# A change to a kernel

A Trainium2 kernel in Tile. Each change is traced through the code before it is run; then its result is given, and at the end why.

## The inputs

From the reference program:

~~~python
D_MODEL = 1024
BATCH = 1
SEQ = 256
DEPTH = 2
N_MEM = 256
HEAD_DIM = 64
ROPE_THETA = 500000.0
ROPE_FRACTION = 4
RMS_EPS = 1e-6
NEG_INF = -1e30
TINY = 1e-20
DSA_HEADS = 8
DSA_IDX_HEADS = 8
DSA_IDX_DIM = 32
DSA_TOPK = 256
DSA_QBLOCK = 128
MOBA_HEADS = 8
MOBA_BLOCK = 256
MOBA_TOPK = 3
MOBA_QBLOCK = 32
NSA_HEADS = 16
NSA_GROUPS = 4
NSA_CMP_LEN = 32
NSA_CMP_STRIDE = 16
NSA_SEL_LEN = 64
NSA_SEL_TOPK = 16
NSA_WINDOW = 512
NSA_QBLOCK = 32
NSA_FORCE = 1e4
MEM_HEADS = 4
MEM_HEAD_DIM = 128
D_FF = ((8 * D_MODEL + 3 * 256 - 1) // (3 * 256)) * 256
AB_SIZES = (DSA_HEADS * HEAD_DIM, HEAD_DIM, HEAD_DIM, DSA_IDX_HEADS * DSA_IDX_DIM, DSA_IDX_DIM, DSA_IDX_HEADS, MOBA_HEADS * HEAD_DIM, MOBA_HEADS * HEAD_DIM, MOBA_HEADS * HEAD_DIM)
AB_WIDTH = sum(AB_SIZES)
AB_MIX_WIDTH = (DSA_HEADS + MOBA_HEADS) * HEAD_DIM
C_SIZES = (NSA_HEADS * HEAD_DIM,) + (NSA_GROUPS * HEAD_DIM,) * 6 + (NSA_HEADS * 3,)
C_WIDTH = sum(C_SIZES)
C_MIX_WIDTH = NSA_HEADS * HEAD_DIM
~~~

The reference program's inputs, by name, type and shape:

~~~text
x: float32 [1, 256, 1024]
mem: float32 [1, 256, 1024]
positions: int32 [1, 256]
norm_mix: float32 [2, 1024]
norm_mem: float32 [2, 1024]
norm_mem_src: float32 [2, 1024]
norm_ffn: float32 [2, 1024]
ab_w_in: float32 [1, 1024, 2472]
ab_w_out: float32 [1, 1024, 1024]
dsa_q_norm: float32 [1, 64]
dsa_k_norm: float32 [1, 64]
moba_q_norm: float32 [1, 64]
moba_k_norm: float32 [1, 64]
nsa_w_in: float32 [1, 1024, 2608]
nsa_w_out: float32 [1, 1024, 1024]
nsa_q_norm: float32 [1, 64]
nsa_kcmp_norm: float32 [1, 64]
nsa_ksel_norm: float32 [1, 64]
nsa_kwin_norm: float32 [1, 64]
nsa_cmp_pos_k: float32 [1, 32, 64]
nsa_cmp_pos_v: float32 [1, 32, 64]
nsa_cmp_w1_k: float32 [1, 2048, 64]
nsa_cmp_w2_k: float32 [1, 64, 64]
nsa_cmp_w1_v: float32 [1, 2048, 64]
nsa_cmp_w2_v: float32 [1, 64, 64]
mem_w_q: float32 [2, 1024, 512]
mem_w_kv: float32 [2, 1024, 1024]
mem_w_o: float32 [2, 512, 1024]
mem_q_norm: float32 [2, 128]
mem_k_norm: float32 [2, 128]
ffn_w_in: float32 [2, 1024, 5632]
ffn_w_out: float32 [2, 2816, 1024]
~~~

## The kernel

This version passes the check below. Parts that the changes do not touch are left out, as marked.

~~~python
import math
from contextlib import ExitStack
import concourse.bass as bass
import concourse.tile as tile
from concourse import mybir
from concourse._compat import with_exitstack
F32 = mybir.dt.float32
F32R = mybir.dt.float32r
I32 = mybir.dt.int32
AF = mybir.ActivationFunctionType
OP = mybir.AluOpType
AX = mybir.AxisListType
P = 128
D = 1024
KD = D // P
SEQ = 256
NT = SEQ // P
# ... lines 18 to 25 left out
DSA_TOP = min(256, SEQ // 4)
G, HG = 4, 4
NCMP = (SEQ - 32) // 16 + 1
# ... lines 29 to 48 left out
NSLAB = 23
TAPS = 8
class Op:
# ... lines 52 to 55 left out
    def best(self):
        if self.deps is None:
            self.deps = [self.est.after(e, outs, ins) for e, outs, ins, _, _ in self.ways]
        r = []
        for d, w in zip(self.deps, self.ways):
            t = max(d, self.est.clk[w[0]], self.est.clk["port"] if self.est.locks(w[0], w[1], w[2]) else 0.0)
            r.append((t + w[3], t, w))
        return min(r, key=lambda q: q[0] + (SHY if q[2][0] == "V" else 0.0))
    def issue(self):
        e, outs, ins, cost, f = self.best()[2]
        self.est.issue(e, outs, ins, cost)
# ... lines 67 to 69 left out
class Steps:
# ... lines 71 to 73 left out
    def spawn(self, g, rank=2):
        self.n += 1
        self.new.append([rank, self.n, g, None])
    def go(self, th):
        for r in th[2]:
            th[3] = r
            if isinstance(r, Op):
                self.ops.append(th)
                return
            if not r():
                self.conds.append(th)
                return
    def run(self):
        while True:
# ... lines 88 to 102 left out
            for th in self.ops:
                _, t, w = th[3].best()
                by.setdefault(w[0], []).append((t, th))
            best = None
            for l in by.values():
                t0 = min(t for t, _ in l) + WAIT
                q = min(((th[0]() if callable(th[0]) else th[0], t, th[1], th) for t, th in l if t <= t0), key=lambda q: q[:3])
                if best is None or q[1] < best[1]:
                    best = q
            th = best[3]
            self.est.now = max(self.est.now, th[3].best()[1])
            self.ops.remove(th)
            th[3].issue()
            self.go(th)
class Est:
# ... lines 118 to 123 stand in the diff
    @staticmethod
    def span(ap):
        d = ap.ap
        lo = ap.offset % max(d[0][0], 1)
        return ap.tensor.name, lo, lo + sum(abs(s) * (n - 1) for s, n in d[1:]) + 1
    def when(self, ap, tab, e="", raw=True):
        k, lo, hi = self.span(ap)
        return max([t + HOP.get(g + e, 0.0) * (raw or e != g) for a, b, t, g in tab.get(k, ())
                    if a < hi and lo < b or raw and g == "PE" != e], default=0.0)
    def end(self, ap):
        return max([t + HOP.get(e + "PE", 0.0) for tab in (self.wr, self.rd) for _, _, t, e in tab.get(self.span(ap)[0], ())], default=0.0)
# ... lines 135 to 138 left out
    def note(self, ap, tab, t, e, over=True):
# ... lines 140 to 143 left out
        l.append((lo, hi, t, e))
    def after(self, e, outs, ins):
# ... lines 146 to 148 left out
        for a in outs:
# ... lines 150 to 152 left out
    def locks(e, outs, ins):
        if e == "V":
            big = [a for a in ins if a.shape[1:] != [1] and tuple(a.shape[1:]) != (1,)]
            return len(big) > 1 and not any(bass.MemoryType.PSUM in str(a.space) for a in (*big, *outs))
        return e == "G"
    def issue(self, e, outs, ins, cost):
        lock = self.locks(e, outs, ins)
        t = max(self.clk[e], self.after(e, outs, ins), self.clk["port"] if lock else 0.0)
        if e == "PE":
            w = int(t / 3.413)
            c = cost * (1 if self.busy.get(w - 1, 0.0) > 1.26 else 2)
            n = 1
            for d in outs[0].shape[1:]:
# ... lines 166 to 171 stand in the diff
            self.clk["port"] = t
        for a in ins:
            self.note(a, self.rd, t, e)
        for a in outs:
            self.note(a, self.wr, t, e)
    class Engine:
        def __init__(self, est, n, e):
            self.est, self.n, self.e = est, n, e
        def __getattr__(self, name):
            f = getattr(self.e, name)
            def call(*a, **k):
                aps = [v for v in (*a, *k.values()) if hasattr(v, "tensor")]
                outs, ins = [aps[0]], aps[1:]
                if name == "tensor_tensor_reduce":
                    outs.append(aps[-1])
                    ins = aps[1:-1]
                elif k.get("accum_out") is not None:
                    outs.append(k["accum_out"])
                    ins = [v for v in ins if v is not k["accum_out"]]
                def do():
                    return f(*a, **{q: v() if q in ("start", "stop") and callable(v) else v for q, v in k.items()})
                return Op(self.est, [(self.n, outs, ins, self.cost(name, a, k, outs, ins), do)])
            return call
        def cost(self, name, a, k, outs, ins):
            n = 1
            for d in (ins[0] if name in ("tensor_reduce", "max") else outs[0]).shape[1:]:
                n *= d
            if self.n == "PE":
# ... lines 200 to 208 stand in the diff
            if self.n == "V":
                two = name in ("tensor_copy", "tensor_scalar", "memset") and not any(bass.MemoryType.PSUM in str(v.space) for v in ins)
                ptr = name != "tensor_copy" and any(hasattr(v, "tensor") and len(v.shape) == 2 and v.shape[1] == 1
                                                    for v in (*a[1:], *k.values())) and n > 1
                if name == "reciprocal":
                    return 0.065 + n * 0.0064
                return 0.065 + n / (1920 if two else 960) + 0.065 * ptr
            if name == "tensor_tensor":
                thin = any(s == 0 and m > 1 for v in ins for s, m in v.ap)
                return 0.3 + 0.165 * n if k["op"] == OP.pow else 0.15 + (0.00166 if thin else 0.0021) * n
            return 0.09 + n * 0.001
class Slots:
# ... lines 221 to 227 left out
    def take(self, shape, dt=F32):
        i = min(self.open, key=self.idle)
        self.open.remove(i)
        t = self.pool.tile(shape, dt, name=f"{self.name}{i}", tag=f"{self.name}{i}", bufs=1)
        if i in self.last:
            self.est.follow(self.last[i], t)
        def free():
            self.open.append(i)
            self.last[i] = t
        return t, free
    def get(self, shape, dt=F32):
        yield self.ready
        return self.take(shape, dt)
@with_exitstack
def trunk(ctx: ExitStack, tc: tile.TileContext, I, out):
    nc = tc.nc
    est = Est(nc)
    V, S, T, PO = est.eng["V"], est.eng["S"], est.eng["PE"], est.eng["G"]
    clk = est.clk
    cp = ctx.enter_context(tc.tile_pool(name="const", bufs=1))
    wp = ctx.enter_context(tc.tile_pool(name="weights", bufs=1))
    hp = ctx.enter_context(tc.tile_pool(name="acts", bufs=1))
    tp = ctx.enter_context(tc.tile_pool(name="tmp", bufs=1))
    pp = ctx.enter_context(tc.tile_pool(name="psum", bufs=1, space=bass.MemoryType.PSUM))
# ... lines 252 to 267 left out
    spawn = ck.spawn
    MM, SP, TP, PV = Slots(est, pp, "mm", 2), Slots(est, pp, "sp", 2), Slots(est, pp, "tp", 2), Slots(est, pp, "po", 2)
    SL = Slots(est, hp, "slab", NSLAB)
    T2, T4, SN, PT = Slots(est, tp, "t2", 4), Slots(est, tp, "t4", 2), Slots(est, tp, "sn", 3), Slots(est, tp, "pt", 2)
    RP = Slots(est, tp, "rope", 3)
    GV = Slots(est, tp, "gv", 2)
# ... lines 274 to 276 left out
    def has(k, n=1):
        return lambda: flags.get(k, 0) >= n
    def tiny(n, name="tiny"):
        return tp.tile([P, n], F32, name=name, tag="tiny", bufs=96)
# ... lines 281 to 294 left out
    def plan_block(key, w, col, n, K, base=0):
        plan_at[key] = len(plan)
        for k0 in range(0, K, 2):
            plan.append((w, col, n, base + k0))
    def load(i, lag=2.0):
        if i < len(plan):
            w, col, n, k0 = plan[i]
            raw, free = RW.take([P, 2, 512])
# ... lines 303 to 307 left out
    class Unit:
        def __init__(self, i):
            n = plan[i][2]
            hl, self.free = WS.take([P, 2, 2, 512], F32R)
# ... lines 312 to 316 left out
    def pusher():
        for i in range(len(plan)):
# ... lines 319 to 321 left out
            at[0] = i
            yield move(u.hi, raw[:, :, :n])
            yield V.tensor_tensor(u.lo, raw[:, :, :n], u.hi.bitcast(F32), op=OP.subtract)
            rfree()
            units.append(u)
            load(i + RAWS)
    at = [0]
# ... lines 329 to 335 stand in the diff
    for L in range(2):
# ... lines 337 to 343 stand in the diff
        plan_block((L, "mv"), I["mem_w_kv"][L], 512, 512, KD)
        for p in range(2):
            for c in (0, 1):
                plan_block((L, "mo", p, c), I["mem_w_o"][L], 512 * c, 512, 2, 2 * p)
        for j, (c, n) in enumerate(FB):
            plan_block((L, "g", j), I["ffn_w_in"][L], c, n, KD)
            plan_block((L, "u", j), I["ffn_w_in"][L], DFF + c, n, KD)
        plan_at[L, "fo"] = len(plan)
        for k in range(0, KF - 2 * LASTC, 2):
            for c in (0, 512):
                plan.append((I["ffn_w_out"][L], c, 512, k))
        for c in (0, 512):
            for k in range(KF - 2 * LASTC, KF, 2):
                plan.append((I["ffn_w_out"][L], c, 512, k))
# ... lines 358 to 384 left out
    gps, f = TP.take([P, 512])
# ... lines 386 to 389 left out
    cm = cp.tile([P, SEQ], F32, name="cm")
    cmi = cp.tile([P, SEQ], F32, name="cmi")
    cmn = cp.tile([P, NT, NCMP], F32, name="cmn")
    sT = gT[:, 64:NG]
    kv = cp.tile([P, 7], F32, name="kv")
# ... lines 395 to 398 left out
    def tables():
# ... lines 400 to 417 left out
        yield V.tensor_tensor(ang, ang, turn, op=OP.max)
        yield V.tensor_scalar(ang, ang, -1.0, math.pi / 2, op0=OP.mult, op1=OP.add)
        yield S.activation(cos, ang, AF.Sin)
        yield has(("mix0", 0), 2)
        nsin = cp.tile([P, NT, HALF], F32, name="nsin")
        yield V.tensor_scalar(nsin, sin, -1.0, None, op0=OP.mult)
        for j, (qi, ki) in enumerate([(0, 1), (2, 3), (4, 5), (4, 6), (4, 7), (8, 10), (9, 11)]):
            yield V.tensor_mul(kv[:, j:j + 1], sT[:, qi:qi + 1], sT[:, ki:ki + 1])
        for b in (0, 64):
            yield V.memset(kv[b:b + ROT, 0:4], 1.0)
        yield V.tensor_scalar(kv[:, 0:4], kv[:, 0:4], -1.0, None, op0=OP.mult)
        gp3, f = yield from TP.get([P, 512])
        own, of = yield from SL.get([NG, 7, ROT])
# ... lines 431 to 450 left out
        yield PO.affine_select(cmn, cmn, pattern=[[P, NT], [-16, NCMP]], compare_op=OP.is_ge, fill=NEG, base=-31,
                         channel_multiplier=1)
        yield V.tensor_scalar(cmi, cm, -1.0, None, op0=OP.mult)
        done("tables")
    def pow_half(o, i):
        n = i.shape[-1]
        yield PO.tensor_tensor(o, i, mhalf[:i.shape[0], :n], op=OP.pow)
    def rope(q, H, a, b, half):
        uw, f = yield from RP.get([P, 2, H, 2, half])
        u, w = uw[:, 0], uw[:, 1]
        qv = q[:, :, :2 * half].rearrange("p h (a b) -> p h a b", a=2)
        yield tt(u, qv, a[:, None, :, :].to_broadcast([P, H, 2, half]), op=OP.mult)
        for h in range(2):
            yield tt(w[:, :, h, :], qv[:, :, 1 - h, :], b[:, None, h, :].to_broadcast([P, H, half]), op=OP.mult)
        yield tt(qv, u, w, op=OP.add)
# ... lines 466 to 470 left out
    def mm3(o, hh, hl, whi, wlo, start, stop):
        yield T.matmul(o, hh, whi, start=start, stop=False)
        yield T.matmul(o, hh, wlo, start=False, stop=False)
        yield T.matmul(o, hl, whi, start=False, stop=stop)
        done("mm")
    def gemm(key, t, h, K, ev, need=None, part=None):
        yield MM.ready
        ps, free = MM.take([P, 512])
        for k0 in range(0, K, 2):
            u = yield from unit(plan_at[key] + k0 // 2)
            if need and k0 % 4 == 0:
                yield has(need[0], need[1] + 1 + k0 // 4)
            for j in range(2):
                a, b = h(k0 + j)
                c, n = part or (0, u.n)
                yield from mm3(ps[:, :n], a, b, u.hi[:, j, c:c + n], u.lo[:, j, c:c + n], k0 + j == 0, k0 + j == K - 1)
                if j and c + n == u.n:
                    u.used()
        spawn(ev(ps[:, :n], free, t))
    def both(key, h, K, ev):
# ... lines 491 to 497 stand in the diff
        v = hp.tile([P, 1], F32, name=f"v{n}{t}")
        r = hp.tile([P, 1], F32, name=f"r{n}{t}")
        yield V.tensor_tensor(v, ss[:, 0:1], ss[:, 1:2], op=OP.add)
        yield V.tensor_scalar(v, v, 1.0 / D, EPS, op0=OP.mult, op1=OP.add)
        yield from pow_half(r, v)
        return v, r
    def evac_gain(ps, free, hi, lo, gain):
# ... lines 505 to 508 left out
        yield tt(lo, v, hi.bitcast(F32), op=OP.subtract)
        vf()
    vr = {}
    def norm(key, t, col, ver):
        gain = gT[:, col:col + KD]
        for h in range(2):
            yield has(("x", t, h), ver)
            xs = x[t][:, 512 * h:512 * h + 512]
            ps, f = yield from TP.get([P, 512])
            for k in range(4):
                yield T.transpose(ps[:, k * P:(k + 1) * P], xs[:, k * P:(k + 1) * P], ident)
# ... lines 520 to 527 stand in the diff
        return vr[key, t]
    def residual(c):
        def ev(ps, free, t):
            xs = x[t][:, 512 * c:512 * c + 512]
            yield V.tensor_tensor(xs, ps, xs, op=OP.add)
            free()
            done(("x", t, c))
        return ev
    def inv_rms(ps, H, dh, v, mul, add_k, r):
        sq, f = yield from T2.get([P, H, dh])
        yield S.activation(sq.rearrange("p h d -> p (h d)"), ps, AF.Square)
        ss = tiny(H, "hss")
        yield V.tensor_reduce(ss, sq, axis=AX.X, op=OP.add)
# ... lines 541 to 543 left out
        yield V.tensor_scalar(ss, ss, mul, e, op0=OP.mult, op1=OP.add)
# ... lines 545 to 570 left out
    def scores(t, sp, spf, items, mask, gate, sn, snf, pv, fin):
# ... lines 572 to 575 left out
        for i, (c0, r) in enumerate(items):
            mx = tiny(1, "mx")
            yield V.tensor_tensor_reduce(sn[:, i * nk:(i + 1) * nk], sp[:, c0:c0 + nk], mask[:, SEQ - nk:], r, 3e38,
                                   OP.add, OP.min, mx)
            ms.append(mx)
        spf()
        sm = tiny(n, "sm")
        for i, mx in enumerate(ms):
            e = sn[:, i * nk:(i + 1) * nk]
            yield S.activation(e, e, AF.Exp, bias=mx, scale=-1.0, accum_out=sm[:, i:i + 1])
# ... lines 586 to 604 left out
        yield V.tensor_scalar(r, s, TINY, None, op0=OP.max)
# ... lines 606 to 608 left out
    def split(ps, free, hi, lo):
        yield move(hi, ps)
        yield V.tensor_tensor(lo, ps, hi.bitcast(F32), op=OP.subtract)
        free()
    def finish(po, pof, t, half):
        hi, f1 = yield from SL.get([P, 4, P], F32R)
        lo, f2 = yield from SL.get([P, 4, P], F32R)
        yield from split(po, pof, hi, lo)
# ... lines 617 to 626 stand in the diff
        rq = {(j, t): hp.tile([P, 8], F32, name=f"rq{j}{t}") for j in range(2) for t in range(NT)}
        bias = {}
        def ev_small(ps, free, t):
            v, r = yield from root("mix0", t)
            c, cf = yield from T2.get([P, 512])
            yield S.activation(c[:, :424], ps, AF.Copy)
            sq = tp.tile([P, HD], F32, name="sqk", tag="sqk", bufs=2)
            ss = tiny(1, "ssk")
# ... lines 635 to 639 left out
            yield has("tables")
# ... lines 641 to 646 left out
            di = tp.tile([P, 4, ID], F32, name="di", tag="dk", bufs=4)
# ... lines 648 to 658 left out
            for j in range(2):
                iqT[t, j] = yield from SL.get([P, 4, P], F32R)
# ... lines 661 to 663 left out
                o = iqT[t, j][0].rearrange("p a b -> p (a b)")
                yield move(o, tps)
                yield V.tensor_tensor(o[64:], tps[64:], o[64:].bitcast(F32), op=OP.subtract)
                f()
            dqf()
            done(("iqT", t))
            k = c[:, :HD].rearrange("p (h d) -> p h d", h=1)
            yield V.tensor_scalar(k, k, rk, 8.0, op0=OP.mult, op1=OP.mult)
            yield from rope(k, 1, ra[:, t, 1], rb[:, t, 1], HALF)
# ... lines 673 to 687 stand in the diff
                        yield T.matmul(sp[:, i * SEQ:(i + 1) * SEQ], iqT[t, (h0 + i) // 4][0][:, (h0 + i) % 4, :], ikT,
                                 start=True, stop=True)
                    rl, rf = yield from SN.get([P, 2, SEQ])
                    yield S.activation(rl[:, :, :nk], sp.rearrange("p (a b) -> p a b", a=2)[:, :, :nk], AF.Relu)
                    f()
                    for i in range(2):
                        hh = h0 + i
                        s = rl[:, i, :nk]
                        if hh == 0:
                            yield V.tensor_scalar(acc[:, :nk], s, iw[:, t, 0:1], None, op0=OP.mult)
                        else:
                            yield V.scalar_tensor_tensor(acc[:, :nk], s, iw[:, t, hh:hh + 1], acc[:, :nk], op0=OP.mult, op1=OP.add)
                    rf()
                for j in range(2):
                    iqT[t, j][1]()
                yield tt(acc[:, :nk], acc[:, :nk], cmi[:, SEQ - nk:], OP.add)
                spawn(top(t, nk, acc))
        def top(t, nk, acc):
            for i in range(DSA_TOP // 8):
                m8 = tiny(8, "m8")
# ... lines 708 to 714 stand in the diff
        def ev_q(j, key):
            def ev(ps, free, t):
                q, qf = yield from T2.get([P, 8, HD])
# ... lines 718 to 729 stand in the diff
            return ev
        def ev_k(ps, free, t):
            q, qf = yield from T2.get([P, 8, HD])
            yield S.activation(q.rearrange("p h d -> p (h d)"), ps, AF.Copy)
# ... lines 734 to 739 stand in the diff
            qf()
            for i in range(2):
                if t == 0:
                    for e in range(2):
                        for jj in range(2):
                            bkT[e, 2 * i + jj] = yield from SL.get([P, 2, SEQ], F32R)
                yield lambda: (1, 2 * i + 1) in bkT
                c = slice(t * P, (t + 1) * P)
                yield from keys_T(lambda h: dd[:, 4 * i + h].rearrange("p a d -> p (a d)"), 4,
                                  [(2 * jj, 2, bkT[0, 2 * i + jj][0][:, :, c], bkT[1, 2 * i + jj][0][:, :, c])
                                   for jj in range(2)], kv[:, 1:2])
            df()
            done("bkT")
        def ev_v(ps, free, t):
            _, r = yield from root("mix0", t)
            yield move(bv[:, t], ps.rearrange("p (h d) -> p h d", h=8), r)
# ... lines 756 to 762 stand in the diff
                    yield has(("bias", t))
                else:
                    yield has(("bqT", t))
                    yield has("bkT", 2)
                    yield has("bv", 2)
                po, pof = yield from PV.get([P, 4, P])
                left = [4]
                def fin(left=left, po=po, pof=pof, t=t, br=br):
                    left[0] -= 1
                    if left[0] == 0:
                        spawn(finish(po, pof, t, br))
                for u in range(4):
                    sp, spf = yield from SP.get([P, 512])
                    sn, snf = yield from SN.get([P, 512])
# ... lines 777 to 786 stand in the diff
                        return [T.matmul(po[64 * i:64 * i + 64, u, :], av[:, b, :] if br == 0 else bv[:, b, 2 * u + i, :],
                                         pt[:, i * (t + 1) + b, :], start=(b == 0), stop=(b == t),
# ... lines 789 to 809 stand in the diff
        pos = hp.tile([32, P], F32, name="posemb")
        yield PO.memset(w2, 0.0)
        w1 = []
        for j in range(4):
            w = yield from SL.get([P, 8, HD])
            w1.append(w)
            for i, s in enumerate("kv"):
                nc.sync.dma_start(w[0][64 * i:64 * i + 64],
                                    I[f"nsa_cmp_w1_{s}"][0, 512 * j:512 * j + 512].rearrange("(t d) h -> d t h", d=HD))
        for i, s in enumerate("kv"):
            nc.sync.dma_start(w2[64 * i:64 * i + 64, 64 * i:64 * i + 64], I[f"nsa_cmp_w2_{s}"][0])
            nc.sync.dma_start(pos[:, 64 * i:64 * i + 64], I[f"nsa_cmp_pos_{s}"][0])
        w1s.update(w1=w1, w2=w2, pos=pos)
        done("cmpw")
    def mixer1():
        qrT, quT = {}, {}
# ... lines 826 to 832 stand in the diff
        def prep():
            yield has("cmpw")
            yield PO.memset(kvT[:, G, 32:], 0.0)
            ps, f = yield from TP.get([P, 512])
            yield T.transpose(ps[:, :32], w1s["pos"], ident[:32, :32])
            yield V.tensor_copy(kvT[:, G, :32], ps[:, :32])
            f()
            done("kvT")
        def ev_kc(ps, free, t):
            c, cf = yield from T2.get([P, G, 2, HD])
            yield S.activation(c, ps.rearrange("p (b g d) -> p g b d", b=2, g=G), AF.Copy, scale=(yield from root("mix1", t))[1])
            free()
            tps, f = yield from TP.get([P, 512])
            for g in range(G):
                yield T.transpose(tps[:, g * P:(g + 1) * P], c[:, g].rearrange("p a d -> p (a d)"), ident)
            yield S.activation(kvT[:, :G, t * P:(t + 1) * P], tps.rearrange("p (a b) -> p a b", a=G), AF.Copy)
            f()
            cf()
            done("kvT")
        def compress():
            yield has("kvT", 3)
            NB = (G + 1) * NCMP
            N = G * NCMP
            w1 = w1s["w1"]
            hps, hf = yield from PV.get([P, 512])
            for tt in range(32):
                if tt % TAPS == 0 and tt:
                    yield has("mm", flags["mm"] + 1)
                for i in range(2):
                    yield T.matmul(hps[64 * i:64 * i + 64, :NB], w1[tt // 8][0][64 * i:64 * i + 64, tt % 8, :],
                             kvT[64 * i:64 * i + 64, :, tt:tt + 16 * (NCMP - 1) + 1:16],
# ... lines 864 to 868 left out
            hs = tp.tile([P, N], F32, name="hs")
            yield S.activation(hs, hps[:, :N], AF.Silu, bias=pb)
# ... lines 871 to 873 left out
            kc2 = tp.tile([N, 2, HD], F32, name="kc2")
            vc = tp.tile([N, HD], F32, name="vc")
            yield V.tensor_copy(vc, cps[:N, HD:P])
            sq = tp.tile([P, HD], F32, name="sqc", tag="sqk", bufs=2)
# ... lines 878 to 887 left out
            for i in range(2):
                yield V.tensor_scalar(kbd[64 * i:64 * i + 64, :, i, :],
                                kps[64 * i:64 * i + 64, :N].rearrange("p (g n) -> p g n", g=G),
                                kv[64 * i:64 * i + 64, 4:5], None, op0=OP.mult)
            f()
            M = 8 * NCMP
            for j in range(2):
                vbig[j] = yield from SL.get([P, 8, HD])
                vb = vbig[j][0]
                sel = tp.tile([N, 2, HG, NCMP], F32, name="sel", tag="sel")
# ... lines 898 to 902 left out
                vt = tp.tile([M, HD], F32, name="vt", tag="vt")
# ... lines 904 to 911 left out
        def ev_sw(br):
            def ev(ps, free, t):
                v, r = yield from root("mix1", t)
                q, qf = yield from T2.get([P, G, HD])
                yield S.activation(q.rearrange("p h d -> p (h d)"), ps[:, :256], AF.Copy)
                rk = tiny(8, "rk8")
                yield from inv_rms(ps[:, :256], G, HD, v, 1.0 / HD, 1.0, rk[:, :G])
                if br == 0:
                    yield S.activation(vv[:, t, :G, :], ps[:, 256:].rearrange("p (h d) -> p h d", h=G), AF.Copy, scale=r)
                free()
                yield from rope(q, G, ra[:, t, 5 + br], rb[:, t, 5 + br], HALF)
                dd, df = yield from T2.get([P, G, 2, HD])
                yield from scale_dup(q, rk[:, :G], G, dd)
                qf()
                if br == 0 and t == 0:
                    for e in range(2):
                        for g in range(G):
                            kT[e, g] = yield from SL.get([P, 2, SEQ], F32R)
                yield lambda: (1, G - 1) in kT
                c = slice(t * P, (t + 1) * P)
                yield from keys_T(lambda g: dd[:, g].rearrange("p a d -> p (a d)"), G,
                                  [(g, 1, kT[0, g][0][:, br:br + 1, c], kT[1, g][0][:, br:br + 1, c]) for g in range(G)],
                                  kv[:, 2 + br:3 + br])
# ... lines 935 to 937 left out
        def ev_vw(ps, free, t):
            _, r = yield from root("mix1", t)
            yield S.activation(vv[:, t, G:, :], ps[:, :256].rearrange("p (h d) -> p h d", h=G), AF.Copy, scale=r)
# ... lines 941 to 947 left out
        def ev_q(j):
            def ev(ps, free, t):
                q, qf = yield from T2.get([P, 8, HD])
                yield move(q.rearrange("p h d -> p (h d)"), ps)
                yield from inv_rms(ps, 8, HD, (yield from root("mix1", t))[0], 1.0, HD, rq[j, t])
                free()
                quT[t, j] = yield from SL.get([P, 4, P])
                tps, f = yield from TP.get([P, 512])
                for i in range(4):
                    yield T.transpose(tps[:, i * P:(i + 1) * P], q[:, 2 * i:2 * i + 2, :].rearrange("p a d -> p (a d)"), ident)
                yield move(quT[t, j][0].rearrange("p a b -> p (a b)"), tps)
                f()
                yield from rope(q, 8, ra[:, t, 4], rb[:, t, 4], HALF)
                def dst(i):
                    qrT[t, 2 * j + i] = yield from SL.get([P, 4, P], F32R)
                    return qrT[t, 2 * j + i][0]
                yield from stack_T(q, dst)
                qf()
                done(("q", j, t))
            return ev
        def cmp_branch(t, j, put, fin):
# ... lines 969 to 999 left out
            if has(("oc", j), 2)():
                vbig[j][1]()
            fin()
        def attention():
            for j in range(2):
                for t in range(NT):
                    yield has(("q", j, t))
                    yield has("kT", 4)
                    yield has("vw", 2)
                    yield has("cmp")
# ... lines 1010 to 1013 left out
                    def fin(left=left, po=po, pof=pof, t=t, j=j):
                        left[0] -= 1
                        if left[0] == 0:
                            spawn(finish(po, pof, t, j))
# ... lines 1018 to 1023 left out
                    spawn(cmp_branch(t, j, put, fin))
                    for u in range(4):
                        g = 2 * j + u // 2
                        h0 = 8 * j + 2 * u
                        for br in range(2) if t else (None,):
# ... lines 1029 to 1031 left out
                            for i in range(2):
                                sc = sp[:, i * 256:i * 256 + 256]
                                if br is None:
                                    sc = sc.rearrange("p (a b) -> p a b", a=2)
                                for e in range(2):
                                    k = kT[e, g][0]
                                    yield T.matmul(sc, qrT[t, g][0][:, 2 * (u % 2) + i, :], k[:, :, :P] if br is None else k[:, br, :],
                                                   start=(e == 0), stop=(e == 1))
                                r = rq[j, t][:, 2 * u + i:2 * u + i + 1]
                                items += [(i * 256 + c, r) for c in ((0, P) if br is None else (0,))]
                            def gate(rc, br=br, h0=h0, t=t):
                                if br is None:
                                    return gt[t][:, h0:h0 + 2, 1:] if rc is None else rc.rearrange("p (a b) -> p a b", a=2)
                                return gt[t][:, h0:h0 + 2, 1 + br] if rc is None else rc
                            def pv(pt, put=put, br=br, g=g, u=u):
                                if br is None:
                                    return [put(i, u, vv[:, 0, G * b + g, :], pt[:, 2 * i + b, :]) for b in range(2) for i in range(2)]
                                return [put(i, u, vv[:, b, G * br + g, :], pt[:, 2 * i + b, :]) for b in range(2) for i in range(2)]
                            spawn(scores(t, sp, spf, items, cm, gate, sn, snf, pv, fin))
# ... lines 1051 to 1056 left out
        spawn(prep())
        spawn(compress())
        spawn(attention())
        for t in range(NT):
            yield from gemm((1, "kc"), t, h[t], KD, ev_kc, (("mix1", t), 0))
        yield from both((1, "ks"), h, KD, ev_sw(0))
        yield from both((1, "kw"), h, KD, ev_sw(1))
        yield from both((1, "vw"), h, KD, ev_vw)
        yield from both((1, "q0"), h, KD, ev_q(0))
        yield from both((1, "q1"), h, KD, ev_q(1))
        yield lambda: len(qrT) == 2 * G and len(quT) == 2 * NT
        spawn(mem_prep(1), 2)
    mT, mvr, mkv = {}, {}, {}
    def mem_prep(L):
        m = I["mem"][0].rearrange("(t p) d -> t p d", p=P)
        for t in range(NT):
            raw, rf = yield from T4.get([P, D])
            nc.sync.dma_start(raw, m[t])
            est.note(raw, est.wr, clk["PE"] + 6.0, "D")
# ... lines 1076 to 1082 stand in the diff
                for k in range(4):
                    yield T.transpose(ps[:, k * P:(k + 1) * P], rs[:, k * P:(k + 1) * P], ident)
                col = 32 + 8 * L + 4 * h
                yield from evac_gain(ps, f, hi[0], lo[0], gT[:, col:col + 4])
                mT[t, h] = (hi, lo)
            rf()
            mvr[t] = yield from ms_root(ss, "m", L, t)
            done(("mT", L, t))
    def msel(t):
        return lambda k: tuple(mT[t, k // 4][e][0][:, k % 4, :] for e in range(2))
    def mem_k(L):
        kT = [hp.tile([P, MH, SEQ], F32R, name=f"mkT{e}") for e in range(2)]
        mkv[L, "k"] = kT
        def ev(ps, free, t):
            q, qf = yield from T2.get([P, MH, MD])
# ... lines 1098 to 1107 left out
            yield move(hi, tv, kv[:, 5 + L:6 + L])
            yield V.scalar_tensor_tensor(lo, tv, kv[:, 5 + L:6 + L], hi.bitcast(F32), op0=OP.mult, op1=OP.subtract)
# ... lines 1110 to 1112 left out
        for t in range(NT):
            yield has(("mT", L, t))
            yield from gemm((L, "mk"), t, msel(t), KD, ev)
    def mem_attn(L):
        vm = hp.tile([P, NT, MH, MD], F32, name="mvm")
        qT, rq = {}, [hp.tile([P, MH], F32, name=f"mrq{t}") for t in range(NT)]
        def ev_q(ps, free, t):
            q, qf = yield from T2.get([P, MH, MD])
            yield S.activation(q.rearrange("p h d -> p (h d)"), ps, AF.Copy)
            yield from inv_rms(ps, MH, MD, (yield from root(("mem", L), t))[0], 1.0, MD, rq[t])
            free()
            qT[t] = (yield from SL.get([P, MH, P], F32R)), (yield from SL.get([P, MH, P], F32R))
            tps, f = yield from TP.get([P, 512])
            for i in range(MH):
                yield T.transpose(tps[:, i * P:(i + 1) * P], q[:, i, :], ident)
            hi, lo = (qT[t][e][0].rearrange("p a b -> p (a b)") for e in range(2))
            yield move(hi, tps)
            yield V.tensor_tensor(lo, tps, hi.bitcast(F32), op=OP.subtract)
            f()
            qf()
            yield has(("mk", L), 2)
            for p in range(2):
                sp, spf = yield from SP.get([P, 512])
                sn, snf = yield from SN.get([P, 512])
                for i in range(2):
                    (qh, ql), (kh, kl) = ([a[:, 2 * p + i, :] for a in b] for b in ((qT[t][0][0], qT[t][1][0]), mkv[L, "k"]))
                    yield from mm3(sp[:, i * SEQ:(i + 1) * SEQ], qh, ql, kh, kl, True, True)
                spawn(mem_pv(t, p, sp, spf, sn, snf))
            for e in range(2):
                qT[t][e][1]()
        def mem_pv(t, p, sp, spf, sn, snf):
# ... lines 1144 to 1147 left out
            for i in range(2):
                yield S.activation(sn[:, i * SEQ:(i + 1) * SEQ], sp[:, i * SEQ:(i + 1) * SEQ], AF.Exp, bias=mx[:, i:i + 1],
# ... lines 1150 to 1153 left out
            yield scale(sn, rc, 2, SEQ)
# ... lines 1155 to 1161 left out
            yield has(("mv", L, p), 2)
# ... lines 1163 to 1167 left out
            hl, hf = yield from SL.get([P, 2, 2, P], F32R)
# ... lines 1169 to 1171 left out
        def ev_v(p):
# ... lines 1173 to 1177 left out
        for t in range(NT):
            yield from gemm((L, "mq"), t, hsel(t), KD, ev_q, ((("mem", L), t), 0))
        for p in range(2):
            for t in range(NT):
                yield from gemm((L, "mv"), t, msel(t), KD, ev_v(p), part=(256 * p, 256))
        for t in range(NT):
            for h in range(2):
                for e in range(2):
                    mT[t, h][e][1]()
        for p in range(2):
            for t in range(NT):
                yield has(("mo", L, t, p))
                hl, hf = mkv[L, "o", t, p]
                for c in range(2):
# ... lines 1192 to 1198 stand in the diff
                for c in range(2):
                    yield from gemm((L, "out", half, c), t, lambda k: (hi[:, k, :], lo[:, k, :]), 4, residual(c))
                f1()
                f2()
    def ffn(L):
        aT = {}
        gs = {}
        def ev_g(ps, free, t):
            n = ps.shape[-1]
            g, gf = yield from T2.get([P, 512])
            yield S.activation(g[:, :n], ps, AF.Silu, scale=(yield from root(("ffn", L), t))[1])
            free()
            gs.setdefault(t, []).append((g, gf))
        def ev_u(c):
            def ev(ps, free, t):
                n = ps.shape[-1]
# ... lines 1215 to 1220 left out
                if t == 0:
                    for i in range(c // 256, (c + n) // 256):
                        aT[i] = ((yield from SL.get([P, 2, SEQ], F32R)), (yield from SL.get([P, 2, SEQ], F32R)))
# ... lines 1224 to 1228 left out
                for k in range(0, m, 2):
                    i = c // 256 + k // 2
                    dst.append((i, tps[:, k * P:(k + 2) * P].rearrange("p (a b) -> p a b", a=2),
# ... lines 1232 to 1240 left out
        for j, (c, n) in enumerate(FB):
            for t in range(NT):
                yield from gemm((L, "g", j), t, hsel(t), KD, ev_g, ((("ffn", L), t), 0))
            for t in range(NT):
                yield from gemm((L, "u", j), t, hsel(t), KD, ev_u(c))
        if L == 0:
            spawn(load_cmp())
        ps = {}
        for t in range(NT):
            for c in range(2):
                R = MM if t == 0 else PV
                yield R.ready
                ps[t, c] = R.take([P, 512])
# ... lines 1254 to 1262 left out
        for i in range(KF // 2 - LASTC):
            yield has(("aT", L, i), 2)
# ... lines 1265 to 1271 left out
        for t in range(NT):
            m = n
            for c in range(2):
                for i in range(KF // 2 - LASTC, KF // 2):
                    yield has(("aT", L, i), 2)
                    yield from fo((yield from unit(i0 + m)), i, c, t)
                    m += 1
                spawn(residual(c)(ps[t, c][0], ps[t, c][1], t))
        for i in range(KF // 2 - LASTC, KF // 2):
            for e in range(2):
                aT[i][e][1]()
# ... lines 1283 to 1289 stand in the diff
    def main():
        ver = 1
        for L in range(2):
            yield from (mixer0 if L == 0 else mixer1)()
            yield from mem_k(L)
            ver += 2
            for t in range(NT):
                spawn(norm(("mem", L), t, 16 + 8 * L, ver))
            yield from project(L)
            ver += 2
            for t in range(NT):
                spawn(norm(("ffn", L), t, 48 + 8 * L, ver))
            yield from mem_attn(L)
            ver += 1
            if L == 0:
                for t in range(NT):
                    spawn(norm("mix1", t, 8, ver))
            yield from ffn(L)
        xo = out.rearrange("b (t p) d -> (b t) p d", p=P)
        for t in range(NT):
            for h in range(2):
                yield has(("x", t, h), ver)
                nc.sync.dma_start(xo[t][:, 512 * h:512 * h + 512], x[t][:, 512 * h:512 * h + 512])
    spawn(main(), 4)
# ... lines 1314 to 1324 left out
def kernel(**inputs):
# ... lines 1326 to 1329 left out
    for name, a in layout(inputs).items():
        arrays[f"in_{name}"] = a
        aps[name] = nc.dram_tensor(f"in_{name}", a.shape, mybir.dt.from_np(a.dtype), kind="ExternalInput").ap()
    o = nc.dram_tensor("out_x", (1, SEQ, D), F32, kind="ExternalOutput").ap()
# ... lines 1334 to 1337 left out
~~~

## The check

Each version is built for the chip and then run in the instruction-level simulator with its race detector on. The run must end, and the outputs must be finite and agree with the reference within bounds. A version can fail by a data race, a semaphore race, a deadlock, NaN or inf, wrong values, a read of memory that it has not written, or a refusal by the build. The simulator fills memory that was never written with NaN and refuses most reads of bytes that still belong to an earlier tile. Tile gives a tile its slot at its first write; tiles of one tag take their slots in the order in which the code first writes them, while other ready work may be reordered; a deadlock over slots is found when the kernel is built.

## Change 1, to the kernel above

~~~diff
--- before.py
+++ after.py
@@ -118,6 +118,7 @@
     def __init__(self, nc):
         self.clk = {"PE": 0.0, "V": 0.0, "S": 0.0, "G": 0.0, "D": 0.0, "port": 0.0}
         self.wr, self.rd, self.busy = {}, {}, {}
+        self.thin = False
         self.now = 0.0
         self.eng = {n: Est.Engine(self, n, e) for n, e in
                     (("PE", nc.tensor), ("V", nc.vector), ("S", nc.scalar), ("G", nc.gpsimd))}
@@ -166,6 +167,10 @@
                 n *= d
             self.busy[w] = self.busy.get(w, 0.0) + cost * ins[0].shape[0] / P * min(1.0, n / P)
             cost = c
+            thin = outs[0].shape[0] <= 64
+            if thin != self.thin:
+                t += 0.09
+            self.thin = thin
         t += cost
         self.clk[e] = t
         if lock:
@@ -200,9 +205,9 @@
                 if name == "transpose":
                     return max(0.03, n * (0.00042 if ins[0].dtype == F32R else 0.00084))
                 if k.get("tile_position", (0, 0))[1]:
-                    return 0.053
+                    return 0.012
                 if ins[0].dtype == F32R:
-                    return n * (1 if n >= 256 else 4) * 0.000422
+                    return n * 0.00043 + 0.009
                 return max(2 * 0.107 * ins[0].shape[-1] / P, n * 4 * 0.000422)
             if self.n == "S":
                 return (0.052 if bass.MemoryType.PSUM in str(ins[0].space) else 0.09) + n / 1200 + 0.09 * sum(hasattr(k.get(q), "tensor") for q in ("scale", "bias", "accum_out"))
@@ -329,7 +334,7 @@
     def haste():
         return 0 if at[0] < cur[0] + AHEAD else 5
     ab, cw = I["ab_w_in"][0], I["nsa_w_in"][0]
-    BL0 = [("s", 512, 424), ("aq", 0, 512), ("bk", 1448, 512), ("bq", 936, 512), ("bv", 1960, 512)]
+    BL0 = [("bk", 1448, 512), ("bq", 936, 512), ("bv", 1960, 512), ("s", 512, 424), ("aq", 0, 512)]
     BL1 = [("kc", 1024, 512), ("ks", 1536, 512), ("kw", 2048, 256), ("vw", 2304, 304), ("q0", 0, 512), ("q1", 512, 512)]
     FB = [(512 * j, min(512, DFF - 512 * j)) for j in range(6)]
     LASTC = 2
@@ -337,7 +342,7 @@
         for k, c, n in (BL0 if L == 0 else BL1):
             plan_block((L, k), ab if L == 0 else cw, c, n, KD)
         plan_block((L, "mk"), I["mem_w_kv"][L], 0, 512, KD)
-        for half in (0, 1):
+        for half in (1, 0) if L == 0 else (0, 1):
             for c in (0, 1):
                 plan_block((L, "out", half, c), (I["ab_w_out"] if L == 0 else I["nsa_w_out"])[0], 512 * c, 512, 4, 4 * half)
         plan_block((L, "mq"), I["mem_w_q"][L], 0, 512, KD)
@@ -491,7 +496,6 @@
         for t in range(NT):
             yield from gemm(key, t, h[t], K, ev)
     hT = [[cp.tile([P, KD, P], F32R, name=f"h{e}{t}") for e in range(2)] for t in range(NT)]
-    junk = tp.tile([P, 512], F32, name="junk")
     def hsel(t):
         return lambda k: (hT[t][0][:, k, :], hT[t][1][:, k, :])
     def ms_root(ss, n, L, t):
@@ -520,8 +524,10 @@
             yield from evac_gain(ps, f, hT[t][0][:, 4 * h:4 * h + 4], hT[t][1][:, 4 * h:4 * h + 4], gain[:, 4 * h:4 * h + 4])
             done((key, t))
         ss = tiny(2, "ss")
+        junk, f = yield from T2.get([P, 512])
         for h in range(2):
             yield S.activation(junk, x[t][:, 512 * h:512 * h + 512], AF.Square, accum_out=ss[:, h:h + 1])
+        f()
         vr[key, t] = yield from ms_root(ss, "h", 0, t)
     def root(key, t):
         yield lambda: (key, t) in vr
@@ -617,10 +623,10 @@
         oT[t, half] = (hi, lo, f1, f2)
         done(("oT", t, half))
     def mixer0():
-        aqT = [[SL.take([P, 4, P], F32R) for _ in range(2)] for _ in range(NT)]
-        akT, akf = SL.take([P, 2, SEQ], F32R)
-        bqT, bkT, iqT = {}, {}, {}
+        akT, akf = [], []
+        aqT, bqT, bkT, iqT = {}, {}, {}, {}
         ikT = hp.tile([P, SEQ], F32R, name="ikT")
+        rowsT = hp.tile([P, G + 1, SEQ], F32, name="kvT", tag="kvT")
         av = hp.tile([P, NT, HD], F32, name="av")
         bv = hp.tile([P, NT, 8, HD], F32, name="bv", tag="v8")
         iw = hp.tile([P, NT, IH], F32, name="iw")
@@ -673,15 +679,20 @@
             dk = tp.tile([P, 2, HD], F32, name="dk", tag="dk", bufs=4)
             yield V.tensor_copy(dk, c[:, None, :HD].to_broadcast([P, 2, HD]))
             cf()
+            if t == 0:
+                a, f = yield from SL.get([P, 2, SEQ], F32R)
+                akT.append(a)
+                akf.append(f)
+            yield lambda: akT
             yield from keys_T(lambda i: dk.rearrange("p a d -> p (a d)"), 1,
-                              [(0, 1, akT[:, 0:1, t * P:(t + 1) * P], akT[:, 1:2, t * P:(t + 1) * P])], kv[:, 0:1])
+                              [(0, 1, akT[0][:, 0:1, t * P:(t + 1) * P], akT[0][:, 1:2, t * P:(t + 1) * P])], kv[:, 0:1])
             done("akT")
         def index():
             yield has("ikT", 2)
             for t in range(NT):
                 yield has(("iqT", t))
                 nk = P * (t + 1)
-                acc = hp.tile([P, SEQ], F32, name="acc", tag="acc", bufs=2)
+                acc = rowsT[:, t, :]
                 for h0 in range(0, IH, 2):
                     sp, f = yield from SP.get([P, 512])
                     for i in range(2):
@@ -708,7 +719,7 @@
                 yield V.max(m8, acc[:, :nk])
                 yield V.match_replace(acc[:, :nk], m8, acc[:, :nk], TAKEN)
             yield V.tensor_scalar(acc[:, :nk], acc[:, :nk], -2e38, -NEG, op0=OP.is_gt, op1=OP.mult)
-            b = hp.tile([P, SEQ], F32, name=f"bias{t}")
+            b = rowsT[:, NT + t, :]
             yield tt(b[:, SEQ - nk:], acc[:, :nk], cm[:, SEQ - nk:], OP.add)
             bias[t] = b
             done(("bias", t))
@@ -718,12 +729,11 @@
                 yield move(q.rearrange("p h d -> p (h d)"), ps)
                 yield from inv_rms(ps, 8, HD, (yield from root("mix0", t))[0], 1.0, HD, rq[j, t])
                 free()
+                yield has("tables")
                 yield from rope(q, 8, ra[:, t, 2 * j], rb[:, t, 2 * j], HALF)
                 def dst(i):
-                    if j == 0:
-                        return aqT[t][i][0]
-                    bqT[t, i] = yield from SL.get([P, 4, P], F32R)
-                    return bqT[t, i][0]
+                    o = (bqT if j else aqT)[t, i] = yield from SL.get([P, 4, P], F32R)
+                    return o[0]
                 yield from stack_T(q, dst)
                 qf()
                 done((key, t))
@@ -734,6 +744,7 @@
             rk = tiny(8, "rk8")
             yield from inv_rms(ps, 8, HD, (yield from root("mix0", t))[0], 1.0 / HD, 1.0, rk)
             free()
+            yield has("tables")
             yield from rope(q, 8, ra[:, t, 3], rb[:, t, 3], HALF)
             dd, df = yield from T4.get([P, 8, 2, HD])
             yield from scale_dup(q, rk, 8, dd)
@@ -756,7 +767,7 @@
             free()
             done("bv")
         def attention():
-            for br, t in ((0, 0), (0, 1), (1, 0), (1, 1)):
+            for br, t in ((1, 0), (1, 1), (0, 0), (0, 1)):
                 if br == 0:
                     yield has(("aqT", t))
                     yield has("akT", 2)
@@ -777,10 +788,10 @@
                     items = []
                     for i in range(2):
                         hh = 2 * u + i
-                        qs = (aqT[t][hh // 4] if br == 0 else bqT[t, hh // 4])[0][:, hh % 4, :]
+                        qs = (bqT if br else aqT)[t, hh // 4][0][:, hh % 4, :]
                         for e in range(2):
                             yield T.matmul(sp[:, i * SEQ:(i + 1) * SEQ], qs,
-                                     akT[:, e, :] if br == 0 else bkT[e, hh // 2][0][:, hh % 2, :],
+                                     akT[0][:, e, :] if br == 0 else bkT[e, hh // 2][0][:, hh % 2, :],
                                      start=(e == 0), stop=(e == 1))
                         items.append((i * SEQ, rq[br, t][:, hh:hh + 1]))
                     def pv(pt, po=po, t=t, br=br, u=u):
@@ -789,21 +800,22 @@
                                          tile_position=(0, 64 * i)) for b in range(t + 1) for i in range(2)]
                     spawn(scores(t, sp, spf, items, bias[t] if br == 0 else cm, None, sn, snf, pv, fin))
                 for i in range(2):
-                    (aqT[t][i] if br == 0 else bqT[t, i])[1]()
-            akf()
-            for e in range(2):
-                for i in range(4):
-                    bkT[e, i][1]()
+                    (aqT[t, i] if br == 0 else bqT[t, i])[1]()
+                if br and t:
+                    for e in range(2):
+                        for i in range(4):
+                            bkT[e, i][1]()
+            akf[0]()
         h = [hsel(t) for t in range(NT)]
         spawn(index())
         spawn(attention())
         for t in range(NT):
-            yield from gemm((0, "s"), t, h[t], KD, ev_small, (("mix0", t), 0))
+            yield from gemm((0, "bk"), t, h[t], KD, ev_k, (("mix0", t), 0))
+        yield from both((0, "bq"), h, KD, ev_q(1, "bqT"))
+        yield from both((0, "bv"), h, KD, ev_v)
+        yield from both((0, "s"), h, KD, ev_small)
+        spawn(mem_prep(0), 2)
         yield from both((0, "aq"), h, KD, ev_q(0, "aqT"))
-        yield from both((0, "bk"), h, KD, ev_k)
-        yield from both((0, "bq"), h, KD, ev_q(1, "bqT"))
-        spawn(mem_prep(0), 2)
-        yield from both((0, "bv"), h, KD, ev_v)
     w1s = {}
     def load_cmp():
         w2 = hp.tile([P, P], F32, name="w2")
@@ -826,7 +838,7 @@
         kT = {}
         vv = hp.tile([P, NT, 8, HD], F32, name="vv", tag="v8")
         gt = [hp.tile([P, G * HG, 3], F32, name=f"gt{t}") for t in range(NT)]
-        kvT = hp.tile([P, G + 1, SEQ], F32, name="kvT")
+        kvT = hp.tile([P, G + 1, SEQ], F32, name="kvT", tag="kvT")
         kbd = hp.tile([P, G, 2, NCMP], F32, name="kbd")
         rq = {(j, t): hp.tile([P, 8], F32, name=f"rq{j}{t}") for j in range(2) for t in range(NT)}
         vbig = {}
@@ -1076,7 +1088,9 @@
             ss = tiny(2, "mss")
             for h in range(2):
                 rs = raw[:, 512 * h:512 * h + 512]
+                junk, f = yield from T2.get([P, 512])
                 yield S.activation(junk, rs, AF.Square, accum_out=ss[:, h:h + 1])
+                f()
                 hi = yield from SL.get([P, 4, P], F32R)
                 lo = yield from SL.get([P, 4, P], F32R)
                 ps, f = yield from TP.get([P, 512])
@@ -1192,7 +1206,7 @@
                     yield from gemm((L, "mo", p, c), t, lambda k: (hl[:, 0, k, :], hl[:, 1, k, :]), 2, residual(c))
                 hf()
     def project(L):
-        for half in range(2):
+        for half in (1, 0) if L == 0 else (0, 1):
             for t in range(NT):
                 yield has(("oT", t, half), L + 1)
                 hi, lo, f1, f2 = oT[t, half]
@@ -1283,7 +1297,7 @@
     for t in range(NT):
         for h in range(2):
             done(("x", t, h))
-    spawn(tables(), 3)
+    spawn(tables(), 2)
     for t in range(NT):
         spawn(norm("mix0", t, 0, 1))
     spawn(pusher(), haste)
~~~

### Trace

**Step 1. The diff in order.**
- `Est.__init__` and `Est.issue`: a `thin` flag adds 0.09 to an estimate. `cost`: new PE constants.
- `BL0` becomes bk, bq, bv, s, aq. The out blocks of layer 0 are planned half 1, then half 0.
- `junk` leaves its fixed tile and is taken from `T2` (4 slots) in `norm` and `mem_prep`.
- `mixer0`: `akT`/`akf` become lists, `aqT` a dict, and `rowsT` [P, 5, 256] takes tag `kvT`, shared with mixer1's `kvT`. `acc` is row t, the bias row NT + t.
- `ev_small` takes the `akT` slab when t == 0. `ev_q` takes slabs for both j. `ev_q` and `ev_k` wait for `tables`.
- `attention` runs branch 1 first; the `bkT` frees move to the end of (1,1). The gemm order and the `mem_prep(0)` spawn move. `project` takes half 1 first in layer 0. `tables` is spawned with rank 2.

**Step 2. Estimator.** `self.thin = False` is set before any `issue`, and `outs[0].shape[0]` exists for every PE output. These values choose the order and engine of emitted ops. Tile tracks the dependencies of whatever order results. A bad order could only hurt through slots, taken up in steps 6 to 8.

**Step 3. Does weight consumption match the plan?** Plan for layer 0: bk, bq, bv, s, aq, mk, out(1,0), out(1,1), out(0,0), out(0,1), mq. Calls: the bk loop, `both` for bq, bv, s, aq, then `mem_k`, then `project` with half 1, c = 0, 1, and half 0. The printed part of `project` starts each half with `for t in range(NT)` and the c loop lies inside it; both c blocks are revisited by t = 1, as in the earlier order. Each block has K = 8, so 4 units, and widths travel in the plan: bk 512 and s 424 are both within [P, 2, 2, 512]. Layer 1 keeps (0, 1) in both places. The `need` on `("mix0", t)` moved to the bk loop, which covers t = 0 and 1 before any `both` runs. The sequences agree.

**Step 4. Names and shapes.** `o = (bqT if j else aqT)[t, i] = yield from SL.get(...)` stores the (tile, free) pair; `o[0]` is returned, and `dst` remains a generator, as its j = 1 path was. Readers use `[t, hh // 4][0][:, hh % 4, :]`, with hh up to 7 giving index 0 or 1. The free is `[1]()`. `yield lambda: akT` is false on the empty list and true after the append, so t = 1 cannot read `akT[0]` early. `attention` waits for `has("akT", 2)` before `akT[0][:, e, :]`; `akf[0]()` follows branch 0. Two `keys_T` calls fill both halves of both rows of `akT`.

**Step 5. `rowsT`.** Rows used are 0, 1 for `acc` and 2, 3 for the bias, out of 5. For t = 0, nk = 128: `acc[:, :128]` is written by head 0's `tensor_scalar` before any read, and `b[:, 128:]` is both written and read through `mask[:, SEQ - nk:]`. For t = 1 all 256 columns are written. Can `kvT` of mixer1 take the slot too early? Its first writers wait for `cmpw`, set by `load_cmp`, which `ffn(0)` spawns; `project(0)` has already waited for every `oT`, and each comes after the scores that read the bias. All `rowsT` accessors are therefore emitted before the second tile's first write, and its release precedes that write. Both tiles have the same size, and the printed hunks remove `acc`, `bias` and `junk`, so space falls.

**Step 6. T2: can `norm` starve for `junk`?** A holder waiting for `root` also holds an MM slot, because `free()` follows `inv_rms`; `root` is evaluated as an argument, before `sq` is taken. MM has 2 slots, so at most two `q` tiles wait on `root`. Others may hold `q` while waiting for `tables`. Possible count: `ev_k(0)` and `ev_q(0)` wait on tables, `ev_k(1)` and `ev_q(1)` on root 1, four slots in all. But `norm` for t = 1 reaches its `T2.get` right after `done((key, t))` of h = 1, and the bk gemm for t = 1 must wait for that same event, then run its remaining matmuls before `ev_k(1)` takes a slot. At that moment only the t = 0 work can hold T2: `q` and `sq`, plus norm 0's own `junk`. At least one slot of four remains. The `root` wait does not close a cycle.

**Step 7. The `tables` wait.** Three `q` tiles may wait for `tables`, and `ev_q(1)` may even want `sq` with none free. In its printed lines `tables` takes const tiles, one TP bank and one slab, and waits for two `("mix0", 0)` marks. The `ev` code needs TP and SL only after `tables` is done, so nothing it wants is held there. Lines 400–417 and 431–450 are left out, so a T2 request there cannot be excluded; the printed lines show none. After `tables`, `ev_k` and `ev_q` use RP, T4, TP, SL and release `q`. The new waits also order `cm`, `kv`, `ra` and `rb` before their early reads in branch 1.

**Step 8. Slabs, 23.** bk 8 + bq 4 = 12 come first. iqT 4 and akT 1 give 17; `mem_prep(0)` wants 8 and aqT 4, total 29. Does the excess lock? Branch 1, once its 12 are held, needs SP, SN, PV, TP and PT; PV has 2 slots, enough for (1,0) and (1,1) without a `finish`. So its 12 slabs are likely freed without another slab being granted. Then 4 (oT branch 1) + 8 + 4 + 1 + 4 = 21, and `finish` of (0,0) fits 2 more: 23. By then `aqT[0]` gives back 2 and `index` gives back iqT, so (0,1) fits too. Could bq be left behind aq? `mem_prep` and aq start only after the gemms of s, while the bk and bq evictions precede them and hold T2 ahead of `ev_small`.

**Step 9. Branch order and SP/SN.** Branch 0 waits for `("bias", t)` before taking PV, SP or SN, so `index` and `top` get theirs. `bkT` is freed after the last (1,1) matmul is emitted; later scores read PSUM only.

**Step 10. `junk` reuse of `f`.** In `mem_prep`, `f()` frees `junk` before `ps, f = ...` rebinds it. In `norm`, the transposes' `f` has been handed to `evac_gain` already. Each `junk` is a write-only output of `Square`, [P, 512], as before.

**Step 11. Weighing.** No printed line yields a race, an unwritten read or wrong values. The riskiest new access is `kvT` sharing its slot with `rowsT`, closed by `yield has("cmpw")` after `project(0)`. The remaining doubt is a slot cycle over T2 or SL through left-out lines. The forecast is a pass.

Verdict before the run: it passes the check (chance of passing: 83 in 100).

### Result

The version passed the check. It also gave the right result on a Trainium2 chip.

## Why change 1 passed

A near version read memory that it had not written, or went out of bounds:

~~~text
RuntimeError: Attempt to read data for sbuf tensor ra_107 (id: 22) accessed memory that's uninitialized
~~~

From that version to this one:

~~~diff
--- before.py
+++ after.py
@@ -730,4 +730,5 @@
                 yield from inv_rms(ps, 8, HD, (yield from root("mix0", t))[0], 1.0, HD, rq[j, t])
                 free()
+                yield has("tables")
                 yield from rope(q, 8, ra[:, t, 2 * j], rb[:, t, 2 * j], HALF)
                 def dst(i):
@@ -744,4 +745,5 @@
             yield from inv_rms(ps, 8, HD, (yield from root("mix0", t))[0], 1.0 / HD, 1.0, rk)
             free()
+            yield has("tables")
             yield from rope(q, 8, ra[:, t, 3], rb[:, t, 3], HALF)
             dd, df = yield from T4.get([P, 8, 2, HD])
@@ -1296,5 +1298,5 @@
         for h in range(2):
             done(("x", t, h))
-    spawn(tables(), 3)
+    spawn(tables(), 2)
     for t in range(NT):
         spawn(norm("mix0", t, 0, 1))
~~~

The most breakable place is the first use of the rope tables. `BL0` and the gemm calls now start with bk, so `ev_k` reaches `rope(q, 8, ra[:, t, 3], ...)` before any code that waits for `tables`; in the kernel before, `s` went first. There the printed `ev_k` and `ev_q` have no such wait, so what protected them was the order of the blocks and the time it gave `tables()`, not a wait.

The rule is from the code and the message: a read depends for its data only on writes emitted before it. A read of `ra` emitted ahead of its write has no producer to wait for. The new `yield has("tables")` in both functions keeps the generator from emitting `rope` until `done("tables")`.

The near version lacks those two lines and also spawns `tables()` with rank 3 instead of 2. In the printed part of `run` a rank only orders ops that are ready at about the same time, so it is the waits that rule the early read out. Its message reads "sbuf tensor ra_107 ... uninitialized". The message does not name the reader; it is likely `ev_k`, whose gemm comes first. That the wait adds no cycle fits the printed lines: `tables()` takes a TP bank and a slab, and `ev_k` and `ev_q` ask for RP, T4, TP and SL only after it. The version also gave the right result on the chip.

The trace in hindsight. Step 7 decided it in one clause: the waits "order `cm`, `kv`, `ra` and `rb`"; step 11 ranked `kvT` riskier.

Step 2, "could only hurt through slots", is false: the near run shows order hurting through an unwritten `ra`. Step 5, "Its first writers wait for `cmpw`", is false, and step 11 repeats it: only `prep` waits; `ev_kc` writes `kvT` without it and is ordered by `main`, which runs mixer1 after `project(0)`. Step 9, "read PSUM only", is false: `scores` also reads `mask` and `r`, though not `bkT`.

Step 3, "Each block has K = 8, so 4 units", is false for the out blocks that it lists: they are planned and consumed with K = 4, so 2 units each, and the sequences still agree.

Recounted: slabs 17, 29, 21 and 23 hold. Step 6 omitted `evac_gain`, partly left out; step 7 rested on left-out lines of `tables`, step 8 on a likely eviction order. The pass settles the slot doubt for the built order.

To carry over. When a change moves blocks so that another consumer is emitted first, check that each consumer of a shared table waits for the table's writer, itself or through work emitted before it, since the old order may have been its only protection.
